# Ordering the token-row writes of the MoE stage on the Scalar engine against the shift-row preparation on Pool

A Trainium2 kernel in raw Bass, reviewed for correctness before it was run.

## The reference

~~~python
import math
import jax, jax.numpy as jnp
from jax import lax
import numpy as np
D_MODEL = 1024
BATCH = 1
SEQ = 128
DEPTH = 2
DEC_BATCH = 1
DEC_SEQ = 256
PAST_LEN = 128
GRID_W = 64
N_EVEN = (DEPTH + 1) // 2
N_ODD = DEPTH // 2
H_A = 4
DK_A = D_MODEL // 16
DV_A = D_MODEL // 8
GK_RANK = 16
GATE_TEMP = 16.0
H_B = 4
DK_B = D_MODEL // 16
DV_B = D_MODEL // 8
CHUNK = 64
REC_SIZES = (H_A * DK_A, H_A * DK_A, H_A * DV_A, H_A * DV_A, H_B * DK_B, H_B * DK_B, H_B * DV_B, H_B * DV_B, 2 * GK_RANK, 4 * H_B)
REC_IN = sum(REC_SIZES)
REC_OUT = H_A * DV_A + H_B * DV_B
HY_ORDER = 2
HY_EMB = 33
HY_BANDS = (HY_EMB - 1) // 2
HY_FFN = 64
HY_TARGET = 1e-2
HY_FAST_PCT = 0.3
HY_SLOW_PCT = 1.5
HY_MAX_DECAY = abs(math.log(HY_TARGET)) / HY_FAST_PCT
HY_MIN_DECAY = abs(math.log(HY_TARGET)) / HY_SLOW_PCT
N_GROUPS = 4
EXP_PER_GROUP = 4
N_EXPERTS = N_GROUPS * EXP_PER_GROUP
TOP_K = 2
D_EXPERT = D_MODEL // 2
N_MOD = 6
POS_THETA = 10000.0
EPS = 1e-6
kernel_name = 'hybrid_prefix_diffusion_gla_mlstm_hyena_hmoe'
def _rmsnorm(x, w):
    x32 = x.astype(jnp.float32)
    y = x32 * lax.rsqrt(jnp.mean(x32 * x32, axis=-1, keepdims=True) + EPS)
    return (y * w.astype(jnp.float32)).astype(x.dtype)
def _modulate(x, w, shift, scale):
    return _rmsnorm(x, w) * (1.0 + scale) + shift
def _ada(cvec, w, b):
    m = jax.nn.silu(cvec) @ w + b
    return jnp.split(m[:, None, :], N_MOD, axis=-1)
def _grid_pos_embed(L):
    f32 = jnp.float32
    rows = L // GRID_W
    r, cl = jnp.meshgrid(jnp.arange(rows, dtype=f32), jnp.arange(GRID_W, dtype=f32), indexing='ij')
    quarter = D_MODEL // 4
    omega = POS_THETA ** (-jnp.arange(quarter, dtype=f32) / quarter)
    def enc(pos):
        a = pos.reshape(-1, 1) * omega[None, :]
        return jnp.concatenate([jnp.sin(a), jnp.cos(a)], axis=-1)
    return jnp.concatenate([enc(r), enc(cl)], axis=-1)
def _to_chunks(t):
    b, l = t.shape[0], t.shape[1]
    return jnp.moveaxis(t.reshape((b, l // CHUNK, CHUNK) + t.shape[2:]), 1, 0)
def _from_chunks(t):
    t = jnp.moveaxis(t, 0, 1)
    return t.reshape((t.shape[0], t.shape[1] * t.shape[2]) + t.shape[3:])
def _gla_scan(q, k, v, g, s0):
    mask = jnp.tril(jnp.ones((CHUNK, CHUNK), dtype=bool))
    def step(S, inp):
        qc, kc, vc, gc = inp
        b = jnp.cumsum(gc, axis=1)
        qe = qc * jnp.exp(b)
        ke = kc * jnp.exp(-b)
        A = jnp.where(mask, jnp.einsum('bthk,bshk->bhts', qe, ke), 0.0)
        o = jnp.einsum('bhts,bshv->bthv', A, vc) + jnp.einsum('bthk,bhkv->bthv', qe, S)
        b_end = b[:, -1]
        S = jnp.exp(b_end)[..., None] * S + jnp.einsum('bshk,bshv->bhkv', kc * jnp.exp(b_end[:, None] - b), vc)
        return S, o
    s_fin, o = lax.scan(step, s0.astype(jnp.float32), (_to_chunks(q), _to_chunks(k), _to_chunks(v), _to_chunks(g)))
    return _from_chunks(o), s_fin
def _mlstm_scan(q, k, v, ig, lf, c0, n0, m0):
    mask = jnp.tril(jnp.ones((CHUNK, CHUNK), dtype=bool))
    def step(carry, inp):
        Cm, n, m = carry
        qc, kc, vc, ic, fc = inp
        b = jnp.cumsum(fc, axis=1).transpose(0, 2, 1)
        it = ic.transpose(0, 2, 1)
        dlog = jnp.where(mask, b[..., :, None] - b[..., None, :] + it[..., None, :], -jnp.inf)
        inter = b + m[..., None]
        m_t = jnp.maximum(inter, jnp.max(dlog, axis=-1))
        w = jnp.exp(dlog - m_t[..., None])
        a_in = jnp.exp(inter - m_t).transpose(0, 2, 1)[..., None]
        s = jnp.einsum('bthk,bshk->bhts', qc, kc) * w
        num = jnp.einsum('bhts,bshv->bthv', s, vc) + a_in * jnp.einsum('bthk,bhkv->bthv', qc, Cm)
        den = jnp.sum(s, axis=-1).transpose(0, 2, 1)[..., None] + a_in * jnp.einsum('bthk,bhk->bth', qc, n)[..., None]
        h = num / jnp.maximum(jnp.abs(den), jnp.exp(-m_t).transpose(0, 2, 1)[..., None])
        b_end = b[..., -1]
        dend = b_end[..., None] - b + it
        m_new = jnp.maximum(b_end + m, jnp.max(dend, axis=-1))
        w_end = jnp.exp(dend - m_new[..., None])
        decay = jnp.exp(b_end + m - m_new)
        Cm = decay[..., None, None] * Cm + jnp.einsum('bhs,bshk,bshv->bhkv', w_end, kc, vc)
        n = decay[..., None] * n + jnp.einsum('bhs,bshk->bhk', w_end, kc)
        return (Cm, n, m_new), h
    f32 = jnp.float32
    fin, h = lax.scan(step, (c0.astype(f32), n0.astype(f32), m0.astype(f32)),
                      (_to_chunks(q), _to_chunks(k), _to_chunks(v), _to_chunks(ig), _to_chunks(lf)))
    return _from_chunks(h), fin
def _rec_mixer(u, st_gla, st_c, st_n, st_m, p, j):
    f32 = jnp.float32
    bsz, L, _ = u.shape
    proj = (u @ p['rec_w_in'][j]).astype(f32)
    offs = np.cumsum(REC_SIZES)[:-1].tolist()
    qa, ka, va, ra, qb, kb, vb, ob, gk_lr, mg = jnp.split(proj, offs, axis=-1)
    qa = qa.reshape(bsz, L, H_A, DK_A) * (DK_A ** -0.5)
    ka = ka.reshape(bsz, L, H_A, DK_A)
    va = va.reshape(bsz, L, H_A, DV_A)
    glog = jax.nn.log_sigmoid(jnp.einsum('bldr,drk->bldk', gk_lr.reshape(bsz, L, 2, GK_RANK), p['gla_gk_w'][j].astype(f32))
                              + p['gla_gk_b'][j].astype(f32)) / GATE_TEMP
    glog = glog.reshape(bsz, L, 2, H_A, DK_A)
    qb = qb.reshape(bsz, L, H_B, DK_B) * (DK_B ** -0.5)
    kb = kb.reshape(bsz, L, H_B, DK_B)
    vb = vb.reshape(bsz, L, H_B, DV_B)
    mg = mg.reshape(bsz, L, 2, 2, H_B) + p['mlstm_gate_b'][j].astype(f32)
    ig = mg[:, :, :, 0]
    lf = jax.nn.log_sigmoid(mg[:, :, :, 1])
    rev = lambda t: t[:, ::-1]
    oa_f, sa_f = _gla_scan(qa, ka, va, glog[:, :, 0], st_gla[:, 0])
    oa_b, sa_b = _gla_scan(rev(qa), rev(ka), rev(va), rev(glog[:, :, 1]), st_gla[:, 1])
    hb_f, (c_f, n_f, m_f) = _mlstm_scan(qb, kb, vb, ig[:, :, 0], lf[:, :, 0], st_c[:, 0], st_n[:, 0], st_m[:, 0])
    hb_b, (c_b, n_b, m_b) = _mlstm_scan(rev(qb), rev(kb), rev(vb), rev(ig[:, :, 1]), rev(lf[:, :, 1]), st_c[:, 1], st_n[:, 1], st_m[:, 1])
    out_a = _rmsnorm(oa_f + rev(oa_b), p['gla_norm_w'][j]).reshape(bsz, L, H_A * DV_A) * jax.nn.silu(ra)
    out_b = _rmsnorm(hb_f + rev(hb_b), p['mlstm_norm_w'][j]).reshape(bsz, L, H_B * DV_B) * jax.nn.sigmoid(ob)
    mix = jnp.concatenate([out_a, out_b], axis=-1).astype(u.dtype) @ p['rec_w_out'][j]
    states = (jnp.stack([sa_f, sa_b], axis=1), jnp.stack([c_f, c_b], axis=1),
              jnp.stack([n_f, n_b], axis=1), jnp.stack([m_f, m_b], axis=1))
    return mix, states
def _hyena_filters(L, p, j):
    f32 = jnp.float32
    t = jnp.linspace(0.0, 1.0, L, dtype=f32)[:, None]
    w = 2.0 * math.pi * jnp.arange(L, dtype=f32)[:, None] / L
    f = jnp.linspace(1e-4, HY_BANDS - 1, HY_BANDS, dtype=f32)[None, :]
    emb = jnp.concatenate([t, jnp.cos(f * w), -jnp.sin(f * w)], axis=-1)
    h = jnp.sin(p['hy_f_freq1'][j].astype(f32) * (emb @ p['hy_f_w1'][j].astype(f32) + p['hy_f_b1'][j].astype(f32)))
    h = jnp.sin(p['hy_f_freq2'][j].astype(f32) * (h @ p['hy_f_w2'][j].astype(f32) + p['hy_f_b2'][j].astype(f32)))
    h = (h @ p['hy_f_w3'][j].astype(f32)).reshape(L, HY_ORDER, 2, D_MODEL)
    decay = jnp.exp(-t * jnp.linspace(HY_MIN_DECAY, HY_MAX_DECAY, D_MODEL, dtype=f32)[None, :])
    h = h * decay[:, None, None, :]
    h_fwd, h_bwd = h[:, :, 0], h[:, :, 1]
    k = jnp.concatenate([h_fwd, jnp.zeros((1, HY_ORDER, D_MODEL), f32), h_bwd[1:][::-1]], axis=0)
    return jnp.fft.rfft(k, axis=0)
def _hyena_mixer(u, p, j):
    f32 = jnp.float32
    L = u.shape[1]
    z = u @ p['hy_w_in'][j]
    z = lax.conv_general_dilated(z, p['hy_conv_w'][j][:, None, :], window_strides=(1,), padding='SAME',
                                 dimension_numbers=('NWC', 'WIO', 'NWC'), feature_group_count=3 * D_MODEL)
    v, x1, x2 = jnp.split(z.astype(f32), 3, axis=-1)
    kf = _hyena_filters(L, p, j)
    bias = p['hy_f_bias'][j].astype(f32)
    def long_conv(s, o):
        y = jnp.fft.irfft(jnp.fft.rfft(s, n=2 * L, axis=1) * kf[None, :, o], n=2 * L, axis=1)[:, :L]
        return y + bias[o] * s
    y = x2 * long_conv(x1 * long_conv(v, 0), 1)
    return y.astype(u.dtype) @ p['hy_w_out'][j]
def _hier_moe(u, p, l):
    f32 = jnp.float32
    g_logits = (u @ p['moe_w_group'][l] + p['moe_b_group'][l]).astype(f32)
    g_idx = jnp.argmax(g_logits, axis=-1)
    g_oh = jax.nn.one_hot(g_idx, N_GROUPS, dtype=f32)
    p_group = jnp.sum(jax.nn.softmax(g_logits, axis=-1) * g_oh, axis=-1)
    e_logits = (u @ p['moe_w_router'][l] + p['moe_b_router'][l]).astype(f32)
    e_logits = e_logits.reshape(u.shape[:2] + (N_GROUPS, EXP_PER_GROUP))
    e_in = jnp.einsum('blge,blg->ble', e_logits, g_oh)
    top_v, top_i = lax.top_k(e_in, TOP_K)
    w = jax.nn.softmax(top_v, axis=-1) * p_group[..., None]
    ids = g_idx[..., None] * EXP_PER_GROUP + top_i
    gates = jnp.einsum('blke,blk->ble', jax.nn.one_hot(ids, N_EXPERTS, dtype=f32), w)
    hg = jnp.einsum('bld,edf->blef', u, p['moe_w_gate'][l])
    hu = jnp.einsum('bld,edf->blef', u, p['moe_w_up'][l])
    h = jax.nn.silu(hg) * hu * gates.astype(u.dtype)[..., None]
    return jnp.einsum('blef,efd->bld', h, p['moe_w_down'][l])
def _trunk(x, cvec, init_states, p):
    finals = []
    for l in range(DEPTH):
        j = l // 2
        sh1, sc1, g1, sh2, sc2, g2 = _ada(cvec, p['ada_w'][l], p['ada_b'][l])
        h = _modulate(x, p['norm1_w'][l], sh1, sc1)
        if l % 2 == 0:
            mix, st = _rec_mixer(h, *init_states[j], p, j)
            finals.append(st)
        else:
            mix = _hyena_mixer(h, p, j)
        x = x + g1 * mix
        h = _modulate(x, p['norm2_w'][l], sh2, sc2)
        x = x + g2 * _hier_moe(h, p, l)
    return _rmsnorm(x, p['norm_f_w']), finals
def setup_inputs(seed: int = 0) -> dict:
    key = jax.random.key(seed)
    ks = iter(jax.random.split(key, 48))
    f32 = jnp.float32
    def nrm(shape, scale):
        return jax.random.normal(next(ks), shape, f32) * scale
    gate_b = nrm((N_EVEN, 2, 2, H_B), 0.1) + jnp.array([0.0, 3.0], f32)[None, None, :, None]
    return {
        'x_prompt': nrm((BATCH, SEQ, D_MODEL), 1.0),
        'x_sample': nrm((DEC_BATCH, DEC_SEQ, D_MODEL), 1.0),
        'state_gla': nrm((DEC_BATCH, N_EVEN, 2, H_A, DK_A, DV_A), 0.5),
        'state_mlstm_c': nrm((DEC_BATCH, N_EVEN, 2, H_B, DK_B, DV_B), 0.5),
        'state_mlstm_n': nrm((DEC_BATCH, N_EVEN, 2, H_B, DK_B), 0.5),
        'state_mlstm_m': nrm((DEC_BATCH, N_EVEN, 2, H_B), 1.0),
        'c': nrm((DEC_BATCH, D_MODEL), 1.0),
        'c_ctx': nrm((D_MODEL,), 1.0),
        'norm1_w': 1.0 + nrm((DEPTH, D_MODEL), 0.02),
        'norm2_w': 1.0 + nrm((DEPTH, D_MODEL), 0.02),
        'norm_f_w': 1.0 + nrm((D_MODEL,), 0.02),
        'ada_w': nrm((DEPTH, D_MODEL, N_MOD * D_MODEL), D_MODEL ** -0.5),
        'ada_b': nrm((DEPTH, N_MOD * D_MODEL), 0.02),
        'rec_w_in': nrm((N_EVEN, D_MODEL, REC_IN), D_MODEL ** -0.5),
        'gla_gk_w': nrm((N_EVEN, 2, GK_RANK, H_A * DK_A), GK_RANK ** -0.5),
        'gla_gk_b': nrm((N_EVEN, 2, H_A * DK_A), 0.1),
        'mlstm_gate_b': gate_b,
        'gla_norm_w': 1.0 + nrm((N_EVEN, DV_A), 0.02),
        'mlstm_norm_w': 1.0 + nrm((N_EVEN, DV_B), 0.02),
        'rec_w_out': nrm((N_EVEN, REC_OUT, D_MODEL), REC_OUT ** -0.5),
        'hy_w_in': nrm((N_ODD, D_MODEL, 3 * D_MODEL), D_MODEL ** -0.5),
        'hy_conv_w': nrm((N_ODD, 3, 3 * D_MODEL), 3 ** -0.5),
        'hy_f_w1': nrm((N_ODD, HY_EMB, HY_FFN), HY_EMB ** -0.5),
        'hy_f_b1': nrm((N_ODD, HY_FFN), 0.1),
        'hy_f_freq1': 1.0 + nrm((N_ODD, HY_FFN), 0.1),
        'hy_f_w2': nrm((N_ODD, HY_FFN, HY_FFN), HY_FFN ** -0.5),
        'hy_f_b2': nrm((N_ODD, HY_FFN), 0.1),
        'hy_f_freq2': 1.0 + nrm((N_ODD, HY_FFN), 0.1),
        'hy_f_w3': nrm((N_ODD, HY_FFN, HY_ORDER * 2 * D_MODEL), 0.01),
        'hy_f_bias': nrm((N_ODD, HY_ORDER, D_MODEL), 0.5),
        'hy_w_out': nrm((N_ODD, D_MODEL, D_MODEL), D_MODEL ** -0.5),
        'moe_w_group': nrm((DEPTH, D_MODEL, N_GROUPS), D_MODEL ** -0.5),
        'moe_b_group': nrm((DEPTH, N_GROUPS), 0.01),
        'moe_w_router': nrm((DEPTH, D_MODEL, N_EXPERTS), D_MODEL ** -0.5),
        'moe_b_router': nrm((DEPTH, N_EXPERTS), 0.01),
        'moe_w_gate': nrm((DEPTH, N_EXPERTS, D_MODEL, D_EXPERT), D_MODEL ** -0.5),
        'moe_w_up': nrm((DEPTH, N_EXPERTS, D_MODEL, D_EXPERT), D_MODEL ** -0.5),
        'moe_w_down': nrm((DEPTH, N_EXPERTS, D_EXPERT, D_MODEL), D_EXPERT ** -0.5),
    }
def reference(x_prompt, x_sample, state_gla, state_mlstm_c, state_mlstm_n, state_mlstm_m, c, c_ctx,
              norm1_w, norm2_w, norm_f_w, ada_w, ada_b, rec_w_in, gla_gk_w, gla_gk_b, mlstm_gate_b,
              gla_norm_w, mlstm_norm_w, rec_w_out, hy_w_in, hy_conv_w, hy_f_w1, hy_f_b1, hy_f_freq1,
              hy_f_w2, hy_f_b2, hy_f_freq2, hy_f_w3, hy_f_bias, hy_w_out, moe_w_group, moe_b_group,
              moe_w_router, moe_b_router, moe_w_gate, moe_w_up, moe_w_down):
    p = dict(norm1_w=norm1_w, norm2_w=norm2_w, norm_f_w=norm_f_w, ada_w=ada_w, ada_b=ada_b,
             rec_w_in=rec_w_in, gla_gk_w=gla_gk_w, gla_gk_b=gla_gk_b, mlstm_gate_b=mlstm_gate_b,
             gla_norm_w=gla_norm_w, mlstm_norm_w=mlstm_norm_w, rec_w_out=rec_w_out,
             hy_w_in=hy_w_in, hy_conv_w=hy_conv_w, hy_f_w1=hy_f_w1, hy_f_b1=hy_f_b1, hy_f_freq1=hy_f_freq1,
             hy_f_w2=hy_f_w2, hy_f_b2=hy_f_b2, hy_f_freq2=hy_f_freq2, hy_f_w3=hy_f_w3, hy_f_bias=hy_f_bias,
             hy_w_out=hy_w_out, moe_w_group=moe_w_group, moe_b_group=moe_b_group,
             moe_w_router=moe_w_router, moe_b_router=moe_b_router, moe_w_gate=moe_w_gate,
             moe_w_up=moe_w_up, moe_w_down=moe_w_down)
    f32 = jnp.float32
    bp = x_prompt.shape[0]
    zero_states = [(jnp.zeros((bp, 2, H_A, DK_A, DV_A), f32), jnp.zeros((bp, 2, H_B, DK_B, DV_B), f32),
                    jnp.zeros((bp, 2, H_B, DK_B), f32), jnp.zeros((bp, 2, H_B), f32)) for _ in range(N_EVEN)]
    y_prompt, ctx_states = _trunk(x_prompt, c_ctx[None, :], zero_states, p)
    cached = [(state_gla[:, j], state_mlstm_c[:, j], state_mlstm_n[:, j], state_mlstm_m[:, j]) for j in range(N_EVEN)]
    x_lat = x_sample + _grid_pos_embed(x_sample.shape[1]).astype(x_sample.dtype)
    y_sample, _ = _trunk(x_lat, c, cached, p)
    new_state_gla = jnp.stack([s[0] for s in ctx_states], axis=1)
    new_state_mlstm_c = jnp.stack([s[1] for s in ctx_states], axis=1)
    new_state_mlstm_n = jnp.stack([s[2] for s in ctx_states], axis=1)
    new_state_mlstm_m = jnp.stack([s[3] for s in ctx_states], axis=1)
    return (y_prompt, y_sample, new_state_gla, new_state_mlstm_c, new_state_mlstm_n, new_state_mlstm_m)
_drawn_inputs = setup_inputs
def setup_inputs(seed=0):
    import zlib
    import numpy as np
    out = dict(_drawn_inputs(seed))
    spreads = {}
    factors = {'state_gla': 3.197,
     'state_mlstm_n': 4.787,
     'state_mlstm_m': 2.669,
     'norm_f_w': 8.077,
     'gla_norm_w': 3.657,
     'mlstm_norm_w': 11.53,
     'moe_b_group': 5.476,
     'moe_b_router': 6.674,
     'norm2_w': 2.712}
    for name, (base, spread) in spreads.items():
        noise = np.random.default_rng([zlib.crc32(name.encode()), seed]).standard_normal(out[name].shape)
        drawn = base * np.exp(spread * noise) if base else spread * noise
        out[name] = __import__('jax').numpy.asarray(drawn.astype(out[name].dtype))
    for name, factor in factors.items():
        out[name] = (out[name] * factor).astype(out[name].dtype)
    return out
~~~

## The kernel before

This version failed with a data race:

~~~text
RaceCondition: Single-core race (core 0)
WRITE(work) without proper synchronization with prior op READ(work) which is Pool instruction #83, but this WRITE is only synchronized with Pool instructions through #58.
Prior Instruction I-710 :  PL TensorTensor wait:S[shift_loaded]>=32 out=[dt.float32@work_set+9216:[[19716, 128], [1, 128], [128, 8]]] in=[dt.float32@work_set+6144:[[19716, 128], [1, 1024]], dt.float32@work_set+8192:[[19716, 128], [1, 1024]]] op=AluOpType.add  update:S[shift_ready]++1
Current Instruction I-1517 : ACT Activation wait:S[bank2_full]>=14 out=[dt.float32@work_set+6144:[[19716, 128], [1, 64], [128, 8]]] in=[dt.float32@ps2_set:[[512, 128], [1, 512]], 0, dt.float32@work_set+18658:[[19716, 128], [1, 1]], 0] func=ActivationFunctionType.Copy  update:S[bank2_free]++1
~~~

Parts that the change does not touch are left out, as marked.

~~~python
import math
from contextlib import ExitStack
import numpy as np
import concourse.bass as bass
from concourse import mybir
F32 = mybir.dt.float32
U32 = mybir.dt.uint32
I32 = mybir.dt.int32
ALU = mybir.AluOpType
ACT = mybir.ActivationFunctionType
AX = mybir.AxisListType
P = 128
D = 1024
DC = D // P
LP, LS = 128, 256
T = LP + LS
NT = T // P
SEQS = [(0, LP), (LP, T)]
H = 4
DK, DV = 64, 128
RANK = 16
NMOD = 6
NG, EPG = 4, 4
NE = NG * EPG
CAP = 96
NTILE = CAP // 32
OVF = 3
XROWS = NE * CAP + OVF * NE * P
DE = D // 2
EPS = 1e-6
RING = 6
SLOT = 4096
NEG = -1.0e30
BIG = 1.0e4
V_CTX, V_C, V_N1, V_N2, V_NF, V_GKB, V_ADA, V_CONV = 0, 8, 16, 32, 48, 56, 60, 156
V_ALL = V_CONV + 72
def tables():
    i = np.arange(P)
    common = np.concatenate([
        np.eye(P), (i[:, None] < i[None, :]), np.tile(i, (P, 1)),
        i[:, None] + P * np.arange(NT)[None, :], np.tile([4, 3, 2, 1], (P, 1)),
        np.tile(CAP * np.arange(NE), (P, 1)), np.tile(NE * CAP - CAP + (P - CAP) * np.arange(NE), (P, 1))], axis=1).astype(np.float32)
# ... lines 43 to 76 left out
def build(nc, A, O):
    ctx = ExitStack()
    with ctx:
        def sb(name, shape, dt=F32):
            return ctx.enter_context(nc.sbuf_tensor(name, shape, dt))
        semaphores = {}
        def S(name):
            if name not in semaphores:
                semaphores[name] = ctx.enter_context(nc.semaphore(name))
# ... lines 86 to 106 left out
        WORK = 19716
        work = sb("work", [P, WORK])
        ps = [ctx.enter_context(nc.psum_tensor(f"ps{b}", [P, 512], F32)) for b in range(8)]
        x_dram = nc.dram_tensor("x_rows", [XROWS, D], F32).ap()
        y_dram = nc.dram_tensor("y_rows", [XROWS, D], F32).ap()
        shift_dram = nc.dram_tensor("shift_rows", [2, 2, D], F32).ap()
# ... lines 113 to 160 left out
        ADA_BANK = 6
# ... lines 162 to 167 left out
        MODS = ["rec", "moe0", "hy", "moe1", "fin"]
        UMODS = ["rec", "hy"]
# ... lines 170 to 257 left out
        STAGES = [(0, 0), (1, 0), (0, 1), (1, 1)]
# ... lines 259 to 298 left out
        REC_ORDER = [(0, ("qka", 3)), (3, ("qkb", 3)), (1, ("va", 2)), (4, ("vb", 2)), (2, ("ra", 2)), (5, ("ob", 2))]
# ... lines 300 to 322 left out
        HIN_SLOT = (3, 4, 1, 2, 3, 4)
# ... lines 324 to 349 left out
        B_ = a.get(4 * T).rearrange("p (m t) -> p m t", m=4)
# ... lines 351 to 478 left out
        REC_SMALL = 2 + 6 + 3 + 12
        squares = {"rec": sq, "moe0": msq, "hy": hsq, "moe1": msq, "fin": hsq}
        MODV = {"rec": (0, 0), "moe0": (0, 3), "hy": (1, 0), "moe1": (1, 3)}
        NVEC = {"rec": V_N1, "moe0": V_N2, "hy": V_N1 + DC, "moe1": V_N2 + DC, "fin": V_NF}
# ... lines 483 to 590 left out
        def _(pool):
# ... lines 592 to 674 left out
            def shift_rows(l):
# ... lines 676 to 681 left out
                for v in range(2):
                    pool.tensor_tensor(shift_bc[:, v, :].rearrange("p (k m r) -> p m r k", k=DC, m=DC),
                                       shift_in[:, v, :].rearrange("p (m r k) -> p m r k", m=DC, k=DC),
                                       shift_in[:, 2, :].rearrange("p (m r k) -> p m r k", m=DC, k=DC), ALU.add).then_inc(S("shift_ready"), 1)
            def moe(l):
                pool.wait_ge(S("shift_ready"), 2 * (l + 1))
                for j in range(2):
                    for hf in range(2):
# ... lines 690 to 705 left out
                def token_rows(written):
                    for u in range(2):
                        pool.wait_ge(S(f"y{u}_stored"), 4 * 16 * (NE // 2) * (l + 1))
                    for j in range(NT):
                        for q in range(2):
                            pool.indirect_dma_start(cmb[:, q, j, :], None, written,
                                                    bass.IndirectOffsetOnAxis(ap=ridx[:, j, q:q + 1], axis=0)).then_inc(S(f"token_rows_{j}"), 16)
                pool.wait_ge(S("overflow_flag"), l + 1)
                over = pool.value_load(flag[0:1, 0:1], min_val=0, max_val=T)
                with pool.If(over > CAP):
                    for n in range(2 * NE * OVF):
                        pool.dma_start(x_dram[NE * CAP + 64 * n:NE * CAP + 64 * n + 64, :].rearrange("p (h n) -> p h n", h=2),
                                       bc(zeros[0:64].unsqueeze(1), [64, 2, 512])).then_inc(S(f"over{l}_cleared"), 16)
                    pool.wait_ge(S(f"over{l}_cleared"), 16 * 2 * NE * OVF)
                    for j in range(NT):
                        for q in range(2):
                            pool.indirect_dma_start(x_dram, bass.IndirectOffsetOnAxis(ap=ridx[:, j, q:q + 1], axis=0),
                                                    utok[:, j, :], None).then_inc(S(f"over{l}_scattered"), 16)
                    pool.wait_ge(S(f"over{l}_scattered"), 16 * 2 * NT)
                    pool.nop().then_inc(S(f"over{l}_x_ready"), 1)
                    pool.wait_ge(S(f"over{l}_y_stored"), 16 * NE * OVF + 16)
                    token_rows(y_dram)
                with pool.Else():
                    token_rows(y_dram[0:NE * CAP, :])
                pool.nop()
            shift_rows(0)
            moe(0)
            for st in range(4):
                pool.wait_ge(S("cross"), st + 1)
                pool.tensor_tensor(Pr[:, :, 0, :], Pr[:, :, 0, :], Pi[:, :, 1, :], ALU.subtract).then_inc(S("y_re"), 1)
                pool.wait_ge(S("y_re"), st + 1)
                pool.wait_ge(S("y_im"), st + 1)
                pool.tensor_tensor(Fs[:, 1, :, :], Pr[:, 0, :, :], Pr[:, 1, :, :], ALU.subtract).then_inc(S("z_odd"), 1)
                for q in (4, 5):
                    evacuated(pool, ("F", st, q))
                pool.tensor_tensor(Yp[:, 0, :], Yp[:, 0, :], Yq[:, 1, :], ALU.subtract).then_inc(S("y_prompt"), 1)
                pool.tensor_tensor(Yp[:, 1, :], Yp[:, 1, :], Yq[:, 0, :], ALU.add).then_inc(S("y_prompt"), 1)
            for q in range(4):
                evacuated(pool, ("inv", 3, q))
            shift_rows(1)
            moe(1)
        @block.scalar
        def _(act):
            nchain = [0]
            def chain(ins):
                nchain[0] += 1
                ins.then_inc(S("act_chain"), 1)
                act.wait_ge(S("act_chain"), nchain[0])
            act.dma_start(tc_[:], A["t_common"]).then_inc(S("tables_loaded"), 16)
            for dst, src in (
                (vrows[0:8, 0, :], A["c_ctx"].rearrange("(a b) -> a b", b=P)),
                (vrows[8:16, 0, :], A["c"].rearrange("o (a b) -> (o a) b", b=P)),
                (vrows[16:32, 0, :], A["norm1_w"].rearrange("l (a b) -> (l a) b", b=P)),
                (vrows[32:48, 0, :], A["norm2_w"].rearrange("l (a b) -> (l a) b", b=P)),
                (vrows[48:56, 0, :], A["norm_f_w"].rearrange("(a b) -> a b", b=P)),
                (vrows[56:60, 0, :], A["gla_gk_b"].rearrange("o d (a b) -> (o d a) b", b=P)),
                (vrows[0:96, 1, :], A["ada_b"].rearrange("l (a b) -> (l a) b", b=P)),
                (vrows[0:72, 2, :], A["hy_conv_w"].rearrange("o t (a b) -> (o t a) b", b=P)),
            ):
                act.dma_start(dst, src).then_inc(S("vec_rows_loaded"), 16)
            evacuated(act, "vec")
            act.wait_ge(S("silc_cleared"), 1)
            act.activation(silc[:, :, 0:2].rearrange("p k v -> p v k"), vecT[:, 0:2 * DC].rearrange("p (v k) -> p v k", v=2),
                           ACT.Silu).then_inc(S("silu_c"), 1)
            def ada_rows(l, pair):
                full(act, ("adam", l, pair))
                if l or pair:
                    full(act, ("adac", l - (pair == 0), (pair - 1) % 3))
                if pair == 2 or l and pair == 0:
                    act.wait_ge(S("shift_stored"), 32 * (l + (pair == 2)))
                free(act.copy(adar, bank(("adam", l, pair))[:]), ("adam", l, pair))
                if pair == 1:
                    evacuated(act, ("adam", l, pair))
                    for hf in range(2):
                        act.dma_start(shift_dram[l, :, hf * 512:(hf + 1) * 512], adar[64 + 32 * hf:66 + 32 * hf, :]).then_inc(S("shift_stored"), 16)
            for j in range(NT):
                full(act, ("x", j, 0))
                free(act.copy(xT[:, 0:4, j * P:(j + 1) * P], bank(("x", j, 0))[:].rearrange("p (n t) -> p n t", n=4)), ("x", j, 0))
            def square_part(name, m):
                x_ready(act, name, m)
                act.activation(squares[name][:, m, :], xT[:, m, :], ACT.Square).then_inc(S("squares"), 1)
            def square(name):
                for m in range(DC):
                    square_part(name, m)
            def root(name):
                full(act, ("ss", name))
                act.wait_ge(S("eps_set"), 1)
                free(act.activation(rstd[:], bank(("ss", name))[:, 0:T], ACT.Sqrt, bias=eps[:, 0:1], scale=1.0 / D), ("ss", name))
            def modulate(name):
                root(name)
                for m in range(DC):
                    add_shift(act, name, m)
            square("rec")
            root("rec")
            ada_rows(0, 0)
            for m in range(DC):
                add_shift(act, "rec", m)
            for m in range(2):
                full(act, ("qka", m))
                free(act.activation(qka[:, m, :], bank(("qka", m))[:, 0:T], ACT.Copy, scale=DK ** -0.5), ("qka", m))
            ada_rows(0, 1)
            for m in range(2):
                full(act, ("qkb", m))
                free(act.activation(qkb[:, m, :], bank(("qkb", m))[:, 0:T], ACT.Copy, scale=DK ** -0.5), ("qkb", m))
            ada_rows(0, 2)
            for m in range(4):
                full(act, ("glog", m))
                act.activation(gt[:, m, :], bank(("glog", m))[:, 0:T], ACT.Abs, bias=col(V_GKB + m)).then_inc(S("glog_abs"), 1)
            act.wait_ge(S("mlstm_f"), 1)
            act.wait_ge(S("rec_small_loaded"), 16 * REC_SMALL)
            act.activation(g36[:, 2, :], g36[:, 1, :], ACT.Abs, bias=mcol[0:36, 1:2]).then_inc(S("f_abs"), 1)
            act.wait_ge(S("glog_abs"), 4)
            chain(act.activation(gt, gt, ACT.Exp, scale=-1.0))
            act.activation(gt, gt, ACT.Ln, bias=ones[:, 0:1]).then_inc(S("gla_ln"), 1)
            act.wait_ge(S("f_abs"), 1)
            chain(act.activation(g36[:, 2, :], g36[:, 2, :], ACT.Exp, scale=-1.0))
            act.activation(g36[:, 2, :], g36[:, 2, :], ACT.Ln, bias=ones[0:36, 0:1]).then_inc(S("mlstm_ln"), 1)
            act.wait_ge(S("gla_diff"), 1)
            act.activation(eq, gt, ACT.Exp, scale=1.0 / 16).then_inc(S("gla_exp"), 1)
            act.activation(ek, gt, ACT.Exp, scale=-1.0 / 16).then_inc(S("gla_exp"), 1)
            act.activation(fexp, fcol, ACT.Exp, scale=1.0 / 16).then_inc(S("gla_fexp"), 1)
            ada_rows(1, 0)
            for j in range(NT):
                full(act, ("ra", j))
                free(act.activation(mix_tok[:, j, 0:512], bank(("ra", j))[:], ACT.Silu), ("ra", j))
            ada_rows(1, 1)
            for j in range(NT):
                full(act, ("ob", j))
                free(act.activation(mix_tok[:, j, 512:], bank(("ob", j))[:], ACT.Sigmoid), ("ob", j))
            for k in range(4):
                full(act, ("keT", k))
                free(act.copy(ke_s[:, 2 * k:2 * k + 2, :], bank(("keT", k))[:, 0:2 * P].rearrange("p (a n) -> p a n", a=2)), ("keT", k))
            act.wait_ge(S("gla_fexp"), 1)
            for d in range(2):
                full(act, ("kv", d, 0))
                for kc in range(2):
                    ins = act.activation(S1[:, d, kc, :], bank(("kv", d, 0))[:, kc * DV:(kc + 1) * DV], ACT.Copy,
                                         scale=fexp[:, 2 * d + kc, 2:3])
                free(ins, ("kv", d, 0))
            ada_rows(1, 2)
            for j in range(NT):
                full(act, ("oa", j))
                act.activation(osq[:, j, :], bank(("oa", j))[:], ACT.Square).then_inc(S("gla_squares"), 1)
            full(act, "mtok")
            act.copy(atok, bank("mtok")[:, 0:108].rearrange("p (j c) -> p j c", j=NT)).then_inc(S("atok"), 1)
            free(act.activation(emt, bank("mtok")[:, 108:216].rearrange("p (j c) -> p j c", j=NT), ACT.Exp), "mtok")
            for j in range(NT):
                full(act, ("oa", j))
            full(act, "kbt")
            free(act.copy(kbt, bank("kbt")[:, 0:2 * P].rearrange("p (a n) -> p a n", a=2)), "kbt")
            for h in range(H):
                kc, r0 = h // 2, (h % 2) * DK
                for d in range(2):
                    c = 4 * d + h
                    full(act, ("nM", d, h))
                    act.activation(qin[r0:r0 + DK, d, kc, :], bank(("nM", d, h))[r0:r0 + DK, P:T], ACT.Exp,
                                   bias=m0b[r0:r0 + DK, c:c + 1]).then_inc(S("qin_exp"), 1)
                    evacuated(act, ("nM", d, h))
                    act.activation(Wm[:, c, :], Wm[:, c, :], ACT.Exp).then_inc(S("weights"), 1)
            for d in range(2):
                full(act, ("C", d))
                free(act.copy(Cout[:, d, :], bank(("C", d))[:, 0:258]), ("C", d))
            n = 0
            for j in range(NT):
                for d in range(2):
                    for hp in range(2):
                        key = ("num", j, d, hp)
                        full(act, key)
                        if n >= 4:
                            act.wait_ge(S("den_read"), n - 3)
                        act.activation(dn[:, 2 * (n % 4):2 * (n % 4) + 2], bank(key)[:, DV:258:129], ACT.Abs).then_inc(S("den_abs"), 1)
                        n += 1
                act.wait_ge(S("h_sum"), 2 * (j + 1))
                act.wait_ge(S("gla_sums"), j + 1)
                act.activation(osq[:, j, :], hs[:, j, :], ACT.Square).then_inc(S("h_squares"), 1)
                act.wait_ge(S("sums"), j + 1)
                act.activation(rms[:, 1, j, :], rms[:, 0, j, :], ACT.Sqrt, bias=eps[:, 0:1], scale=1.0 / DV).then_inc(S("head_rms"), 1)
            for j in range(NT):
                for hf in range(2):
                    full(act, ("mixT", j, hf))
                    free(act.copy(uT[:, 4 * hf:4 * hf + 4, j * P:(j + 1) * P], bank(("mixT", j, hf))[:].rearrange("p (n t) -> p n t", n=4)), ("mixT", j, hf))
            def sine(n):
                act.wait_ge(S("sin_in"), n + 1)
                act.activation((h1T, h2T[0:64])[n], srt[:, 0, :], ACT.Sin).then_inc(S("sin_out"), 1)
            def spectrum(st):
                for q in range(6):
                    full(act, ("K", st, q))
                    free(act.copy(Kf[st % 2][:, q, :], bank(("K", st, q))[:]), ("K", st, q))
            def moe(l):
                if l == 0:
                    for m in range(DC):
                        square_part("moe0", m)
                        if m in (3, 6):
                            sine(m // 3 - 1)
                else:
                    square("moe1")
                full(act, ("rtt", l))
                act.wait_ge(S("eps_set"), 1)
                act.activation(R1[8], bank(("rtt", l))[:, 96:192].rearrange("p (j c) -> p j c", j=NT)[:, :, 0], ACT.Sqrt,
                               bias=eps[:, 0:1], scale=1.0 / D).then_inc(S("token_rms"), 1)
                act.wait_ge(S("token_rstd"), l + 1)
                for j in range(NT):
                    for hf in range(2):
                        key = ("xt", l, j, hf)
                        full(act, key)
                        dst = utok[:, j, :].rearrange("p (k m r) -> p m r k", k=DC, m=DC)[:, 4 * hf:4 * hf + 4]
                        free(act.activation(dst, bank(key)[:].rearrange("p (m r k) -> p m r k", m=4, k=DC), ACT.Copy,
                                            scale=R1[6][:, j:j + 1]), key)
                act.wait_ge(S("exp_in"), l + 1)
                act.activation(R5[1], R5[0], ACT.Exp).then_inc(S("exp_out"), 1)
                def rows_in(it, u):
                    full(act, (l, u, "X", 0), it)
                    free(act.copy(xg[:, u, 0:4, :], bank((l, u, "X", 0))[:, 0:4 * CAP].rearrange("p (k s) -> p k s", k=4)), (l, u, "X", 0))
                def silu(it, u, i):
                    full(act, (l, u, "GU", i), it)
                    act.activation(sg[:, (NTILE * u + i) % 2, :], bank((l, u, "GU", i))[:, 0:P], ACT.Silu).then_inc(S("silu_out"), 1)
                def rows_out(it, u, i):
                    full(act, (l, u, "Y", i), it)
                    if i == 0 and (not isinstance(it, int) or it + l):
                        act.wait_ge(S(f"y{u}_stored"), it * 64 + l * (NE // 2) * 64)
                    free(act.copy(ysb[:, u, i, :], bank((l, u, "Y", i))[:, 0:256]), (l, u, "Y", i))
                def body(it, first, last):
                    for u in range(2):
                        for i in range(NTILE):
                            if u + i or not first:
                                silu(it, u, i)
                                b_it, b_u, b_i = (it, u, i - 1) if i else (it, 0, NTILE - 1) if u else (it - 1, 1, NTILE - 1)
                                rows_out(b_it, b_u, b_i)
                            else:
                                rows_in(0, 0)
                                silu(it, u, i)
                            if i == (2 if first and not u else 0) and not (last and u):
                                rows_in(it + u, 1 - u)
                body(0, True, False)
                with act.Fori(1, NE // 2 - 1) as it:
                    body(it, False, False)
                body(NE // 2 - 1, False, True)
                rows_out(NE // 2 - 1, 1, NTILE - 1)
                act.wait_ge(S("overflow_flag"), l + 1)
                over = act.value_load(flag[0:1, 0:1], min_val=0, max_val=T)
                with act.If(over > CAP):
                    for c in range(OVF):
                        with act.Fori(0, NE) as e:
                            n = e + NE * c
                            act.wait_ge(S(f"over{l}_x"), n + 1)
                            act.copy(xov[:, 0:4, :], ps[0][:].rearrange("p (k s) -> p k s", k=4)).then_inc(S(f"over{l}_xcopy"), 1)
                            act.wait_ge(S(f"over{l}_gu"), n + 1)
                            act.activation(sov, ps[2][:], ACT.Silu).then_inc(S(f"over{l}_silu"), 1)
                            act.wait_ge(S(f"over{l}_down"), n + 1)
                            act.copy(yov[:, 0:512], ps[5][:]).then_inc(S(f"over{l}_ya"), 1)
                    act.wait_ge(S(f"over{l}_y_stored"), 16 * NE * OVF + 16)
                with act.Else():
                    act.nop()
                act.nop()
            moe(0)
            spectrum(0)
            square("hy")
            modulate("hy")
            zdst = [zc[:, m % 2, :] if m < 2 * DC else x2T[:, m - 2 * DC, :] for m in range(3 * DC)]
            for m in range(3 * DC):
                full(act, ("z", m))
                if 2 <= m < 2 * DC:
                    full(act, ("zt", m - 2))
                act.activation(zdst[m], bank(("z", m))[:, 0:T], ACT.Copy, scale=col(V_CONV + 3 * DC + m)).then_inc(S("conv_mid"), 1)
                if 1 <= m <= 2 * DC:
                    q = m - 1
                    full(act, ("zt", q))
                    dst = (v_tok if q < DC else x1_tok)[:, :, (q % DC) * P:(q % DC + 1) * P]
                    free(act.copy(dst, bank(("zt", q))[:, 0:T].rearrange("p (j n) -> p j n", j=NT)), ("zt", q))
            for st in range(4):
                for r in range(2):
                    full(act, ("F", st, r))
                    free(act.copy(Fo[:, r, :], bank(("F", st, r))[:]), ("F", st, r))
                if st < 3:
                    spectrum(st + 1)
            moe(1)
            square("fin")
            root("fin")
            for j in range(NT):
                full(act, ("out", j, 0))
                free(act.copy(x_out[:, j, 0:512], bank(("out", j, 0))[:]), ("out", j, 0))
        @block.vector
        def _(v):
            nchain = [0]
            def chain(ins):
                nchain[0] += 1
                ins.then_inc(S("dve_chain"), 1)
                v.wait_ge(S("dve_chain"), nchain[0])
            v.memset(silc[:], 0.0).then_inc(S("silc_cleared"), 1)
            v.memset(ones[:], 1.0).then_inc(S("ones_set"), 1)
            v.memset(eps[:], EPS).then_inc(S("eps_set"), 1)
            full(v, "vec")
            free(v.tensor_copy(vecT[:], bank("vec")[:, 0:V_ALL]), "vec")
            v.wait_ge(S("x_loaded"), 48)
            v.tensor_tensor(x_in[:, 1:3, :], x_in[:, 1:3, :], pos_in, ALU.add).then_inc(S("x_pos"), 1)
            for j in range(NT):
                full(v, ("x", j, 1))
                free(v.tensor_copy(xT[:, 4:8, j * P:(j + 1) * P], bank(("x", j, 1))[:].rearrange("p (n t) -> p n t", n=4)), ("x", j, 1))
            def ada_cols(l, pair):
                key = ("adac", l, pair)
                at = V_ADA + l * NMOD * DC + 2 * DC * pair
                full(v, key)
                rows = bank(key)[:].rearrange("p (m q r) -> p m q r", m=4, q=4)[:, :, :, 0:2]
                bias = vecT[:, at:at + 2 * DC].rearrange("p (q m) -> p m q", m=4).unsqueeze(3)
                out = ada[:, l, 2 * DC * pair:2 * DC * (pair + 1), :].rearrange("p (q m) v -> p m q v", m=4)
                free(v.tensor_tensor(out, rows, bc(bias, [P, 4, 4, 2]), ALU.add), key)
            def modulate(name):
                s = squares[name]
                if name != "fin":
                    l, part = MODV[name]
                    evacuated(v, ("adac", l, (part + 1) // 2))
                    if name != "rec":
                        v.wait_ge(S("xn"), UMODS.index(name) * DC)
                    v.scalar_tensor_tensor(mA[:], ada[:, l, (part + 1) * DC:(part + 2) * DC, :], 1.0,
                                           bc(vecT[:, NVEC[name]:NVEC[name] + DC].unsqueeze(2), [P, DC, 2]),
                                           ALU.add, ALU.mult).then_inc(S("mA_ready"), 1)
                    v.wait_ge(S("mA_ready"), MODS.index(name) + 1)
                evacuated(v, ("ss", name))
                chain(v.reciprocal(rstd[:], rstd[:]))
                for m in range(DC):
                    if name == "fin":
                        v.scalar_tensor_tensor(uT[:, m, :], xT[:, m, :], col(V_NF + m), rstd[:],
                                               ALU.mult, ALU.mult).then_inc(S("fin_u"), 1)
                        continue
                    for q, (a0, a1) in enumerate(SEQS):
                        ins = v.scalar_tensor_tensor(s[:, m, a0:a1], xT[:, m, a0:a1], mA[:, m, q:q + 1], rstd[:, a0:a1],
                                                     ALU.mult, ALU.mult)
                    ins.then_inc(S("xn"), 1)
            def residual(key, m, l, part):
                full(v, key)
                for q, (a0, a1) in enumerate(SEQS):
                    ins = v.scalar_tensor_tensor(xT[:, m, a0:a1], bank(key)[:, a0:a1], mod(l, part, m, q),
                                                 xT[:, m, a0:a1], ALU.mult, ALU.add)
                free(ins, key)
            ada_cols(0, 0)
            modulate("rec")
            for m in range(2, 4):
                full(v, ("qka", m))
                free(v.tensor_copy(qka[:, m, :], bank(("qka", m))[:, 0:T]), ("qka", m))
            full(v, "gk")
            v.wait_ge(S("gkw_cleared"), 1)
            free(v.tensor_copy(gkT, bank("gk")[0:32, 0:T]), "gk")
            ada_cols(0, 1)
            full(v, "mg")
            v.wait_ge(S("g36_cleared"), 1)
            v.tensor_copy(g36[:, 0, :], bank("mg")[0:36, 0:T])
            v.tensor_copy(g36[:, 1, :], bank("mg")[64:100, 0:T]).then_inc(S("mlstm_f"), 1)
            v.wait_ge(S("mlstm_f"), 1)
            v.wait_ge(S("rec_small_loaded"), 16 * REC_SMALL)
            free(v.tensor_scalar(g36[:, 0, :], g36[:, 0, :], mcol[0:36, 0:1], None, ALU.add), "mg")
            for m in range(2, 4):
                full(v, ("qkb", m))
                free(v.tensor_copy(qkb[:, m, :], bank(("qkb", m))[:, 0:T]), ("qkb", m))
            ada_cols(0, 2)
            for m in range(DC):
                u_ready(v, "rec", m)
            for m in range(4):
                full(v, ("glog", m))
                v.wait_ge(S("glog_abs"), m + 1)
                free(v.tensor_scalar(B_[:, m, :], bank(("glog", m))[:, 0:T], col(V_GKB + m), 0.0, ALU.add, ALU.min), ("glog", m))
            v.wait_ge(S("gla_ln"), 1)
            evacuated(v, ("glog", 3))
            chain(v.tensor_tensor(B_, B_, gt, ALU.subtract))
            for m in range(4):
                for a0, a1 in SEQS:
                    src, dst = B_[:, m, a0:a1], gt[:, m, a0:a1]
                    if m >= 2:
                        src, dst = src[:, ::-1], dst[:, ::-1]
                    ins = v.tensor_tensor_scan(dst, bc(ones[:, 0:1], [P, a1 - a0]), src, 0.0, ALU.mult, ALU.add)
            chain(ins)
            v.tensor_copy(refs[:, 0:2, :], gt[:, 0:2, 63::P])
            chain(v.tensor_copy(refs[:, 2:4, :], gt[:, 2:4, 64::P]))
            for d, (first, second, end) in enumerate(((1, 2, LP - 1), (2, 1, 0))):
                r = refs[:, 2 * d:2 * d + 2, :]
                fc = fcol[:, 2 * d:2 * d + 2, :]
                v.tensor_copy(fc[:, :, 0:1], r[:, :, first:first + 1])
                v.tensor_tensor(fc[:, :, 1:2], r[:, :, second:second + 1], r[:, :, first:first + 1], ALU.subtract)
                ins = v.tensor_tensor(fc[:, :, 2:3], gt[:, 2 * d:2 * d + 2, end:end + 1], r[:, :, 0:1], ALU.subtract)
            chain(ins)
            v.tensor_tensor(gt.rearrange("p m (j t) -> p (m j) t", j=NT), gt.rearrange("p m (j t) -> p (m j) t", j=NT),
                            bc(refs.rearrange("p m j -> p (m j)").unsqueeze(2), [P, 4 * NT, P]),
                            ALU.subtract).then_inc(S("gla_diff"), 1)
            for j in range(NT):
                full(v, ("va", j))
                free(v.tensor_copy(va[:, j, :], bank(("va", j))[:]), ("va", j))
            for j in range(NT):
                full(v, ("vb", j))
                free(v.tensor_copy(vb[:, j, :, 0:DV], bank(("vb", j))[:].rearrange("p (h n) -> p h n", h=H)), ("vb", j))
                if j == 1:
                    ada_cols(1, 0)
            v.wait_ge(S("mlstm_ln"), 1)
            chain(v.tensor_scalar(g36[:, 1, :], g36[:, 1, :], mcol[0:36, 1:2], 0.0, ALU.add, ALU.min))
            chain(v.tensor_tensor(g36[:, 1, :], g36[:, 1, :], g36[:, 2, :], ALU.subtract))
            def scans(src, dst, op, init):
                for d in range(2):
                    for q, (a0, a1) in enumerate(SEQS):
                        r = slice(32 * d, 32 * d + 4)
                        s_, d_ = g36[r, src, a0:a1], g36[r, dst, a0:a1]
                        if d:
                            s_, d_ = s_[:, ::-1], d_[:, ::-1]
                        ins = v.tensor_tensor_scan(d_, bc(ones[r, 0:1], [4, a1 - a0]), s_, init(r, q), ALU.mult, op)
# ... lines 1107 to 1146 left out
            SPAN = (((0, 0, P), (1, P, 3 * P), (2, 3 * P, 4 * P)), ((0, 0, P), (1, P, 2 * P), (2, 2 * P, 4 * P)))
            FROM = ((0, P, 2 * P), (0, P, P))
# ... lines 1149 to 1213 left out
            TWO_PI_HI, MAGIC = 6.28125, 1.5 * 2 ** 23
# ... lines 1215 to 1278 left out
            def moe(l):
# ... lines 1280 to 1308 left out
                for hf in range(2):
                    evacuated(v, ("xt", l, NT - 1, hf))
                v.wait_ge(S("shift_ready"), 2 * (l + 1))
                v.tensor_tensor(utok[:, NT - 1, :], utok[:, NT - 1, :], shift_bc[:, 1, :], ALU.add).then_inc(S("u_rows"), 1)
                full(v, ("pos", l))
# ... lines 1314 to 1433 left out
            for st, (c, od) in enumerate(STAGES):
                half = slice(c * 512, (c + 1) * 512)
                K = Kf[st % 2]
# ... lines 1437 to 1475 left out
        def _(pe):
# ... lines 1477 to 1686 left out
            PB = {(0, 0): [(0, 0)], (0, 1): [(1, P)], (0, 2): [(1, 2 * P), (2, 3 * P)],
# ... lines 1688 to 1735 left out
            CP, SP, GRP, GIP, CE, SE, CO, SO, NCO, NSO, GRE, GIE, GRO, GIO = (thy[:, n * P:(n + 1) * P] for n in range(14))
# ... lines 1737 to 1999 left out
_OUTS = [(1, LP, D), (1, LS, D), (1, 1, 2, H, DK, DV), (1, 1, 2, H, DK, DV), (1, 1, 2, H, DK), (1, 1, 2, H)]
def kernel(**inputs):
# ... lines 2002 to 2005 left out
    for name, a in list(inputs.items()) + list(tables().items()):
        a = np.ascontiguousarray(a)
        arrays[f"in_{name}"] = a
        A[name] = nc.dram_tensor(f"in_{name}", a.shape, mybir.dt.from_np(a.dtype), kind="ExternalInput").ap()
    O = [nc.dram_tensor(f"out_{i}", shape, F32, kind="ExternalOutput").ap() for i, shape in enumerate(_OUTS)]
# ... lines 2011 to 2014 left out
~~~

## The change

The MoE stage builds token-major rows in `utok` from PSUM on the Scalar engine. Pool and Vector then add a broadcast shift row, `shift_bc`, which Pool prepares from `shift_in`. `shift_in` shares storage with `utok`, so the Scalar engine now waits until both shift additions of layer `l` have finished before it writes the first token row. The wait reuses the existing `shift_ready` semaphore, which Pool raises twice per layer.

~~~diff
--- before.py
+++ after.py
@@ -902,8 +902,9 @@
                 full(act, ("rtt", l))
                 act.wait_ge(S("eps_set"), 1)
                 act.activation(R1[8], bank(("rtt", l))[:, 96:192].rearrange("p (j c) -> p j c", j=NT)[:, :, 0], ACT.Sqrt,
                                bias=eps[:, 0:1], scale=1.0 / D).then_inc(S("token_rms"), 1)
+                act.wait_ge(S("shift_ready"), 2 * (l + 1))
                 act.wait_ge(S("token_rstd"), l + 1)
                 for j in range(NT):
                     for hf in range(2):
                         key = ("xt", l, j, hf)
~~~

## The check

The check is the build for the chip, then a run in the instruction-level simulator with its race detector on. The run must end, and the outputs must be finite and agree with the reference within bounds. The ways it can end:

A. it passes
B. a data race: two accesses to the same memory (SBUF, PSUM or DRAM) that nothing orders, a PSUM bank conflict among them
C. a semaphore race: a wait that different increments can meet, or an increment or clear that is not ordered with a wait and can change what the wait sees
D. deadlock or hang: instructions wait on each other for ever, whether the build finds the cycle, the simulator stops, or the run times out
E. NaN or inf turns up in an output or on the way
F. wrong values: finite, but they differ from the reference by more than the check allows
G. a read of memory that was never written or still holds another tile's data, or an access out of bounds
H. the build refuses the kernel: no space, an operand or instruction that the hardware rules do not allow, or a check of the builder such as low-precision accumulation
I. the chip stops the program with an error

## The review, before the run

**The reported race.** The earlier message pairs a Pool read of `work+6144` and `work+8192`, 1024 floats each, with a Scalar write at `work+6144`, pattern `[1,64],[128,8]`.

The read is `shift_rows(0)` at `v=0`. Its operands `shift_in[:, 0, :]` and `shift_in[:, 2, :]` place `shift_in` at 6144..9216, and the output places `shift_bc` from 9216. The write has the shape of `utok[:, j, :]` with `hf=0`, so `utok` shares words with `shift_in`. Three rows of 1024 fit both buffers exactly.

**Does the wait cover every reader?** `shift_rows` loops `for v in range(2)` and each addition ends with `.then_inc(S("shift_ready"), 1)`. The count is 2 after layer 0 and 4 after layer 1.

`act.wait_ge(S("shift_ready"), 2 * (l + 1))` therefore needs both additions of its own layer. The `v=1` addition reads 7168..8192 and 8192..9216, and it is covered too. The increment sits on the producing instruction, so it marks completion. The loads into `shift_in` come before those additions, as the `shift_loaded` wait on the first one shows, so the write-after-write is closed as well.

The wait stands before the `for j` loop, so all six `xt` evacuations are behind it.

**Semaphore meaning.** Only Pool raises `shift_ready`, in program order. Layer 1's increments come after `moe(0)` and all four Hyena stages on Pool. No other increment can satisfy a wait for 2 or 4, and nothing shown clears it.

**Deadlock, layer 0.** Pool's `shift_rows(0)` needs `shift_dram`, stored by `ada_rows(0, 1)` early in the Scalar program. In the failing run the Pool read was the prior access, so Pool got there without the Scalar write. No wait stands between the two additions. `moe(0)` on Pool, which needs evacuated `xt` banks, comes after `shift_rows(0)`.

**Deadlock, layer 1.** Pool runs `shift_rows(1)` after `evacuated(pool, ("inv", 3, q))` for four `q`. The Scalar engine's Hyena work is finished before it enters `moe(1)`. `ada_rows(1, 1)` ran in the recurrent phase. The load has to precede the `utok` writes because of the overlap, so it cannot sensibly wait for them.

**Other users of `utok` and `shift_bc`.**
- Vector waits for `evacuated(v, ("xt", l, NT - 1, hf))` and for `shift_ready` before it adds to row 2.
- Pool waits on its own `shift_ready` before it reads `shift_bc`. The Trainium skill's GPSIMD Engine Reference says consecutive Pool instructions are not a barrier between cores.
- The scatter's wait on `u_rows` is in lines not shown. It would order both adders before the DMA reads, and Pool's later `y{u}_stored` wait lies behind the MoE work of the layer.

**`adar` reuse.** `ada_rows` waits for 32 at (0,2) and (1,0), and for 64 at (1,2), against two DMAs of 16 per layer. The copy is complete before each store through `evacuated(act, ...)`. Safe.

**Layout.** Features are split `(m r k)` and stored `(k m r)` in both `utok` and `shift_bc`. Rows 64 and 96 of `adar` hold the two halves of part 3, which is the second shift. Consistent.

**Build.** No new buffer, semaphore or operand appears; the change is one more sequencer wait. It delays no data the Scalar engine owes Pool's shift preparation.

**Least trusted place.** `shift_rows(1)` loads over 6144..9216 and writes `shift_bc` from 9216, in storage that Hyena buffers may have used. Its guard is the four `inv` evacuations. They should retire the operands of the last inverse transform and its gating, and Pool's own stage operations are behind it. Part of that function and the arena map are not shown, and the failing run stopped in layer 0, so this half is untested. A second missing edge there would be another data race. Numerics of the token-major shift are likewise unconfirmed by a finished run.

Chances: A 0.70, B 0.17, C 0.01, D 0.03, E 0.01, F 0.05, G 0.01, H 0.01, I 0.01.

Forecast: A

## The result

The version deadlocked.

~~~text
DeadlockException: Deadlock detected!
simulate(): machine quiescent with 53 timeline(s) still parked — deadlock:
  core 0 I-1768: parked on SemWait { wait: SyncWait { sync_type: semaphore, id: 187, ant_name: Some("xn"), wait_mode: sem_ge_imm, wait_value: Some(9), wait_reg: None }, receive_overhead_ns: 8 }
  core 0 I-1769: parked on DeviceAcquire { device: Engine { engine: Activation, component: WAIT_STAGE }, role: OTHER, parts: DeviceParts { mask: 65535, mode: 0 } }
  core 0 I-1771: parked on DeviceAcquire { device: Engine { engine: Activation, component: WAIT_STAGE }, role: OTHER, parts: DeviceParts { mask: 65535, mode: 0 } }
  core 0 I-1772: parked on DeviceAcquire { device: Engine { engine: Activation, component: WAIT_STAGE }, role: OTHER, parts: DeviceParts { mask: 65535, mode: 0 } }
  core 0 I-1774: parked on DeviceAcquire { device: Engine { engine: Activation, component: WAIT_STAGE }, role: OTHER, parts: DeviceParts { mask: 65535, mode: 0 } }
  core 0 I-1775: parked on DeviceAcquire { device: Engine { engine: Activation, component: WAIT_STAGE }, role: OTHER, parts: DeviceParts { mask: 65535, mode: 0 } }
  core 0 I-1777: parked on DeviceAcquire { device: Engine { engine: Activation, component: WAIT_STAGE }, role: OTHER, parts: DeviceParts { mask: 65535, mode: 0 } }
  core 0 I-1778: parked on DeviceAcquire { device: Engine { engine: Activation, component: WAIT_STAGE }, role: OTHER, parts: DeviceParts { mask: 65535, mode: 0 } }
  core 0 I-1780: parked on DeviceAcquire { device: Engine { engine: Activation, component: WAIT_STAGE }, role: OTHER, parts: DeviceParts { mask: 65535, mode: 0 } }
  core 0 I-1786: parked on DeviceAcquire { device: Engine { engine: Activation, component: ISSUE_QUEUE }, role: OTHER, parts: DeviceParts { mask: 65535, mode: 0 } }
  core 0 I-3166: parked on SemWait { wait: SyncWait { sync_type: semaphore, id: 229, ant_name: Some("mA_ready"), wait_mode: sem_ge_imm, wait_value: Some(3), wait_reg: None }, receive_overhead_ns: 11 }
  core 0 I-356: parked on SemWait { wait: SyncWait { sync_type: semaphore, id: 103, ant_name: Some("bank3_full"), wait_mode: sem_ge_imm, wait_value: Some(43), wait_reg: None }, receive_overhead_ns: 0 }
  core 0 I-6504: parked on DeviceAcquire { device: Engine { engine: PE, component: WAIT_STAGE }, role: OTHER, parts: DeviceParts { mask: 65535, mode: 0 } }
  core 0 I-6504: parked on SemWait { wait: SyncWait { sync_type: semaphore, id: 188, ant_name: Some("u_chunks"), wait_mode: sem_ge_imm, wait_value: Some(9), wait_reg
~~~

## The repair

A later version passed the same check. Against the failing version:

~~~diff
--- before.py
+++ after.py
@@ -1014,19 +1014,19 @@
                 s = squares[name]
                 if name != "fin":
                     l, part = MODV[name]
                     evacuated(v, ("adac", l, (part + 1) // 2))
                     if name != "rec":
                         v.wait_ge(S("xn"), UMODS.index(name) * DC)
                     v.scalar_tensor_tensor(mA[:], ada[:, l, (part + 1) * DC:(part + 2) * DC, :], 1.0,
                                            bc(vecT[:, NVEC[name]:NVEC[name] + DC].unsqueeze(2), [P, DC, 2]),
                                            ALU.add, ALU.mult).then_inc(S("mA_ready"), 1)
-                    v.wait_ge(S("mA_ready"), MODS.index(name) + 1)
+                    v.wait_ge(S("mA_ready"), UMODS.index(name) + 1)
                 evacuated(v, ("ss", name))
                 chain(v.reciprocal(rstd[:], rstd[:]))
                 for m in range(DC):
                     if name == "fin":
                         v.scalar_tensor_tensor(uT[:, m, :], xT[:, m, :], col(V_NF + m), rstd[:],
                                                ALU.mult, ALU.mult).then_inc(S("fin_u"), 1)
                         continue
                     for q, (a0, a1) in enumerate(SEQS):
                         ins = v.scalar_tensor_tensor(s[:, m, a0:a1], xT[:, m, a0:a1], mA[:, m, q:q + 1], rstd[:, a0:a1],
~~~

## Why

**The cause.** The fault is an old line in Vector's `modulate`, which the change did not touch: `v.wait_ge(S("mA_ready"), MODS.index(name) + 1)`. `MODS` is `["rec", "moe0", "hy", "moe1", "fin"]`, so for `"hy"` the wait asks for 2 + 1 = 3.

**The count.** In the code shown, `mA_ready` is raised only by the statement just above the wait, `...ALU.add, ALU.mult).then_inc(S("mA_ready"), 1)`, once per call whose name is not `"fin"`. `moe0` cannot be one of those calls. Such a call would evaluate `UMODS.index(name)` with `UMODS = ["rec", "hy"]`, and Python would raise an error while the kernel was being built. So `rec` brings the count to 1 and `hy` brings it to 2, and the code shown holds no third increment; the run, parked at 3, agrees.

**The order of events.**
- Vector runs `modulate("rec")`, raises `mA_ready` to 1 and waits for 1. It then raises `xn` eight times, once for each of the `DC = 8` chunks.
- In `modulate("hy")` it passes `v.wait_ge(S("xn"), UMODS.index(name) * DC)`, a wait for 8. It issues the product that raises `mA_ready` to 2 and then waits for 3.
- The waiter and the only holder are the same engine. The product stands directly before the wait, and nothing shown after the wait raises the count.

**The rest of the message.** The `xn` increments for `hy` stand behind that wait in Vector's program, so `xn` stays at 8. Scalar's `modulate("hy")` calls `add_shift(act, name, m)`. Its body is left out, but I-1768 waits for `xn` at 9, the first `hy` chunk. The other Activation entries wait for that engine's wait stage or issue queue. PE waits for `u_chunks` at 9, which fits the first `hy` chunk again. The entry waiting for `mA_ready` at 3 is the root: among the names that reach this line, only `hy` gives 3.

**What the added wait did.** `act.wait_ge(S("shift_ready"), 2 * (l + 1))` has no part in the deadlock. The version before carries the same `MODS` wait, but its run stopped earlier at the race on `work+6144`. With that race ordered, this run went on to the Hyena modulation. The new wait is not among the parked entries printed.

**The repair.** Its one changed line is `v.wait_ge(S("mA_ready"), UMODS.index(name) + 1)`: 1 for `rec`, 2 for `hy`, the true totals after each product. The later version passed the same check, and the repair leaves the `shift_ready` wait in place.

It is a cure and not a silencing. A wait for 2 still needs the `hy` product to complete before `mA` is read as a scalar operand. The Trainium skill's VectorE page says the drain after each Vector instruction does not make a same-engine read-after-write safe. The `xn` wait before the product had already been counted by `UMODS` and needed no change.

**Not settled.** The message is cut off and reports 53 parked timelines. The entry waiting for `bank3_full` at 43 cannot be assigned to an engine from the lines shown, though it cleared along with the rest once the one line was changed.

## On a chip

A chip would hang as well, because Vector would wait for a third increment that no instruction makes. This rests on the count in the code and on the Trainium skill's Debugging Trainium Hangs page, which names unsatisfiable semaphore waits as a cause of hangs; no chip run is shown.

## The review in hindsight

The review's two deadlock paragraphs looked only at whether the new wait can be met. For layer 1 it wrote "The Scalar engine's Hyena work is finished before it enters `moe(1)`", which is right as program order, but the argument took for granted, without a count, that the Hyena section runs to its end. It also saw that "the failing run stopped in layer 0, so this half is untested", then went on "A second missing edge there would be another data race" and gave D 0.03. The untested half could hold a wrong count as easily as a missing edge.

The code shown was enough to suspect it, though lines left out could have held another increment. In Vector's `modulate`, one wait counts by `UMODS` and the next by `MODS`. Only `rec`, which skips the first, and `hy` can reach the second, which asks `hy` for 3 where the code shown raises 2.

Its account of the change holds up: the later passing version keeps the `shift_ready` wait, and neither run after the change is reported to have stopped on a race.

## What to carry to other kernels

When a version stopped at an early fault, everything the run had not reached is unchecked by that run, so count increments against waits there as carefully as in the changed lines. Where a wait value comes from a position in a list, check that every entry up to that position raises the semaphore exactly as many times as the formula counts for it. Two lists of stage names used side by side in one function are a reason to count each semaphore against its own list.
